# A change to a kernel

A Trainium2 kernel in raw Bass. Each change is traced through the code before it is run; then its result is given, and at the end why.

## The inputs

From the reference program:

~~~python
D_MODEL = 1024
BATCH = 1
SEQ = 1024
DEPTH = 2
DEC_BATCH = 8
DEC_SEQ = 4
PAST_LEN = 1024
PAGE_SIZE = 128
N_META = 16
N_A_LAYERS = (DEPTH + 1) // 2
N_C_LAYERS = DEPTH // 2
W_A = D_MODEL // 2
H_A = 8
DH_A = W_A // H_A
Q_BLOCK = 128
SB_BIAS_INIT = -6.0
W_B = D_MODEL // 2
POOL_WINDOWS = (2, 4, 8, 16)
POOL_GROUPS = len(POOL_WINDOWS)
POOL_GC = W_B // POOL_GROUPS
POOL_MAX = max(POOL_WINDOWS)
INNER_C = 2 * D_MODEL
H_C = 4
DH_C = INNER_C // H_C
CONV_W = 4
CHUNK = 128
EPS = 1e-6
F32 = jnp.float32
kernel_name = 'hybrid_stickbreak_pool_mlstm_decoder_step'
~~~

The reference program's inputs, by name, type and shape:

~~~text
x_prompt: float32 [1, 1024, 1024]
x_sample: float32 [8, 4, 1024]
cache_sb_k: float32 [1, 80, 128, 8, 64]
cache_sb_v: float32 [1, 80, 128, 8, 64]
page_table: int32 [8, 8]
state_pool: float32 [1, 8, 15, 512]
state_C: float32 [1, 8, 4, 512, 512]
state_n: float32 [1, 8, 4, 512]
state_m: float32 [1, 8, 4]
state_conv: float32 [1, 8, 3, 2048]
meta_tokens: float32 [16, 1024]
norm_g: float32 [2, 1024]
final_norm_g: float32 [1024]
w_in_a: float32 [1, 1024, 3072]
w_out_a: float32 [1, 1024, 1024]
sb_bias: float32 [1, 8]
w_pool: float32 [1, 4, 128, 128]
pool_scale: float32 [1, 512]
w_in_c: float32 [1, 1024, 4104]
b_gate_c: float32 [1, 8]
conv_w: float32 [1, 4, 2048]
conv_b: float32 [1, 2048]
w_q: float32 [1, 4, 512, 512]
w_k: float32 [1, 4, 512, 512]
w_v: float32 [1, 4, 512, 512]
skip_c: float32 [1, 2048]
outnorm_g: float32 [1, 2048]
w_out_c: float32 [1, 2048, 1024]
~~~

## The kernel

This version passes the check below. Parts that the changes do not touch are left out, as marked.

~~~python
from contextlib import ExitStack
import concourse.bass as bass
import numpy as np
from concourse import mybir
F32 = mybir.dt.float32
F32R = mybir.dt.float32r
I32 = mybir.dt.int32
BF16 = mybir.dt.bfloat16
ALU = mybir.AluOpType
ACT = mybir.ActivationFunctionType
P = 128
D = 1024
KD = D // P
META = 16
SEQ = 1024
B = 8
TS = 4
NS = B * TS
PROMPT = META + SEQ
R8 = 64
S0 = 32
T = PROMPT + R8
# ... lines 23 to 25 left out
WA = 512
HA = 8
DA = 64
PAIRS = HA // 2
PAST = 1024
PAGES = PAST // P
PW = (2, 4, 8, 16)
PRE = 15
# ... lines 34 to 37 left out
INNER = HC * DH
CW = 4
CP = CW - 1
KI = INNER // P
SQ = NS + META
XT = SQ + SEQ
XCH = ((0, 358), (358, 716), (716, XT))
GW = XT + NT + B + XT
NEG = -1e30
BANK = 512
# ... lines 48 to 79 left out
def tok(ap, i):
    return ap[:, META + P * i:META + P * (i + 1)] if i < NT else ap[:, PROMPT:T]
# ... lines 82 to 93 left out
class Space:
    def __init__(self, nc, ctx, stage):
        self.nc, self.ctx, self.stage, self.sems, self.place = nc, ctx, stage, [], {}
# ... lines 97 to 101 left out
    def sb(self, name, shape, dt=F32):
        self.place[name] = -(-self.nc.sbuf_base // 32) * 32
# ... lines 104 to 107 left out
    def over(self, old, name, shape, dt, skip=0):
        return self.nc.alloc_sbuf_tensor_at(f"{self.stage}_{name}", shape, dt, offset=self.place[old] + skip)
    def ps(self, name, shape):
        return self.ctx.enter_context(self.nc.psum_tensor(f"{self.stage}_{name}", shape, F32))
    def sem(self, name):
        self.sems.append(self.nc.alloc_semaphore(name=f"{self.stage}_{name}"))
        return self.sems[-1]
SBUF_TOP = 229344
XS = 4
KS = 4
WR = 3
# ... lines 119 to 137 left out
def even_input(nc, d, const, half, wcol, bias, biasN, table, x_bufs, work, vcol, prefT, xh, xl, mixT, qT, kT, v, kt, qS, kS, last_rows, pool_bufs, w, w_in, kt_out, v_out):
    u, win, wp, un, edge = pool_bufs
    with ExitStack() as ctx:
# ... lines 141 to 147 left out
        ps = s.ps("ps", [P, 8, BANK])
        const_in, landed, turned, constants_saved, g_in, edge_zero = (
            s.sem(n) for n in ("const_in", "landed", "turned", "constants_saved", "g_in", "edge_zero"))
        x_in = [s.sem(f"x_in{m}") for m in range(NT + 1)]
# ... lines 152 to 160 left out
        def x_rows(m):
# ... lines 162 to 190 left out
        def _(sp):
# ... lines 192 to 221 left out
            def store_keys(p):
                prompt, c = d["out_kp"].rearrange("l b t h c -> (l b t) (h c)"), slice(P * p, P * (p + 1))
                sp.wait_ge(side_done, 3 * p + 3)
                sp.dma_start(prompt[META:PROMPT].rearrange("(i p) c -> p i c", p=P)[:, :, c], kt[:, p % 2, 0:NT, :]).then_inc(kt_out[p % 2], 16)
                sp.dma_start(prompt[0:META, c], kt[0:META, p % 2, NT, :]).then_inc(kt_out[p % 2], 16)
# ... lines 227 to 241 left out
            sp.dma_start(prompt[META:PROMPT].rearrange("(i p) c -> p i c", p=P), v[:, 0:NT, :]).then_inc(v_out, 16)
            sp.dma_start(prompt[0:META, :], v[0:META, NT, :]).then_inc(v_out, 16)
# ... lines 244 to 246 left out
        def _(pe):
# ... lines 248 to 299 left out
            def mix_window(n, g):
# ... lines 301 to 309 left out
                pe.matmul(rest[:, SC - 736:T - 736], wp[:, g, :], sample_u(ww), start=True, stop=True).then_inc(full, 1)
# ... lines 311 to 327 left out
            def values(h):
                for i in range(NT + 1):
# ... lines 330 to 332 left out
                    for k in range(KD):
                        if i == 0 and k % VK == 0:
                            pe.wait_ge(wl_done, NF + 1 + VP * h + k // VK + 1)
                        high, low = tok(xh[:, k, :], i), tok(xl[:, k, :], i)
# ... lines 337 to 370 left out
        def _(act):
            def high(t):
                act.wait_ge(w_in[t % WR], 16 * (t // WR + 1))
# ... lines 374 to 376 left out
            def high_pieces(tiles, count, freed):
                for t in tiles:
                    act.wait_ge(w_in[t % WR], 16 * (t // WR + 1))
# ... lines 380 to 406 left out
            def squares(m):
                rows = x_rows(m)
                act.wait_ge(x_in[m], 32 if x_order[m] == NT else 16)
# ... lines 410 to 414 left out
            def high_x(m):
                i = x_order[m]
                act.wait_ge(xt_full, m + 1)
                for b in range(2):
                    k = slice(4 * b, 4 * b + 4)
                    if i < NT:
                        act.activation(xh[:, k, META + P * i:META + P * (i + 1)], x_bank(m, b), ACT.Copy).then_inc(xh_done, 1)
                    else:
                        act.activation(xh[:, k, 0:META], x_bank(m, b)[:, :, 0:META], ACT.Copy)
                        act.activation(xh[:, k, PROMPT:T], x_bank(m, b)[:, :, 0:R8], ACT.Copy).then_inc(xh_done, 1)
            act.dma_start(g_row[:, :], d["norm_g"][0:1, :].to_broadcast([P, D])).then_inc(g_in, 16)
# ... lines 426 to 444 left out
        def _(dve):
            link = chain(dve, link_s)
            def low(t):
                dve.wait_ge(wh_done, t + 1)
                dve.tensor_tensor(wl[:, t % 2], w[:, t % WR], wh[:, t % 2].bitcast(F32), ALU.subtract).then_inc(wl_done, 1)
# ... lines 450 to 456 left out
            def windows(g):
# ... lines 458 to 470 left out
                dve.tensor_tensor(win[:, 0, PRE:2 * PRE], edge[:, :], uu[:, PRE:2 * PRE], ALU.subtract).then_inc(diff_done, 1)
# ... lines 472 to 499 left out
            def mean(m):
                rows, q = x_rows(m), m % 2
                dve.wait_ge(ss_ready, m + 1)
                dve.tensor_scalar(stat[0:rows, q, 1:2], stat[0:rows, q, 0:1], 1.0 / D, EPS, ALU.mult, ALU.add).then_inc(msq_ready, 1)
# ... lines 504 to 569 left out
def attention_steps(nc, d, const, half, biasB, biasN, biasR, biasR_in, mixT, qT, kT, v, kt_out, v_out, table, kp, k_in, vp, v_in0, v_early):
# ... lines 571 to 576 left out
    with ExitStack() as ctx:
# ... lines 578 to 581 left out
        ps = s.ps("ps", [P, 8, BANK])
        z_full, tail_done, sig_done, rest_done, a_done, t_full, t_done, o_full, o_done, one_set = (
            s.sem(n) for n in ("z_full", "tail_done", "sig_done", "rest_done", "a_done", "t_full", "t_done", "o_full", "o_done", "one_set"))
# ... lines 585 to 596 left out
        def _(sp):
# ... lines 598 to 601 left out
            for b in range(B // 2):
                for h in range(HA):
                    r = 32 * (h // 2) + 8 * b + TS * (h % 2)
                    sp.dma_start(biasR[r:r + TS, 0:1], d["sb_bias"][:, h:h + 1].to_broadcast([TS, 1])).then_inc(biasR_in, 16)
# ... lines 606 to 608 left out
            for p in range(PAIRS - 1):
                sp.wait_ge(z_full, 2 * (NT + 1) * (p + 1))
# ... lines 611 to 613 left out
        def _(pe):
            def scores(g):
                p, t = GROUPS[g]
                rows = R8 if t == 0 else P
                if g >= 1:
                    pe.wait_ge(sig_done, 2 * g)
# ... lines 620 to 629 left out
                for j in range(2):
# ... lines 631 to 635 left out
                    last.then_inc(z_full, 1)
# ... lines 637 to 649 left out
            def weigh(g):
# ... lines 651 to 658 left out
                for b in blocks:
                    for j in range(2):
                        last = pe.matmul(ps[DA * j:DA * (j + 1), output_bank(2 * g + j), 0:rows], v[:, b, P * p + DA * j:P * p + DA * (j + 1)], aT[:, j, b, 0:rows],
                                         start=(b == blocks[0]), stop=(b == NT))
                        if b == NT:
                            last.then_inc(o_full, 1)
# ... lines 665 to 673 left out
        def _(act):
            def tail(n):
                p, t, j = step(n)
                act.wait_ge(z_full, n + 1)
# ... lines 678 to 683 left out
            def sigmoids(n):
                p, t, j = step(n)
                rows, L, h = META if t == 0 else P, min(keys[t], 2 * BANK), 2 * p + j
                act.wait_ge(z_full, n + 1)
# ... lines 688 to 691 left out
                act.activation(neg[0:rows, n % PN, 0:L], z, ACT.Sigmoid, bias=biasN[0:rows, h:h + 1], scale=-1.0).then_inc(sig_done, 1)
            def copy_turned(n):
                p, t, j = step(n)
                rows = META if t == 0 else P
                if n >= 2:
                    act.wait_ge(o_full, n - 1)
# ... lines 698 to 718 left out
        def _(dve):
            dve.memset(aT[:, :, NT, :], 0.0).then_inc(one_set, 1)
            dve.memset(rest[:, :, :], 1.0).then_inc(one_set, 1)
            def weights(n):
                p, t, j = step(n)
                rows, L = META if t == 0 else P, keys[t]
                dve.wait_ge(sig_done, n + 1)
# ... lines 726 to 734 left out
            def output(n):
# ... lines 736 to 739 left out
                dve.wait_ge(o_full, n + 1)
# ... lines 741 to 751 left out
def load_pages(eng, table, cache, b, j0, n, dst, sem):
# ... lines 753 to 773 left out
        done = sum(1 for f in SLOTS_FREE if n >= f)
        in_q = a >= q_at and b <= q_at + pair * done
        in_k = a >= k_at and b <= k_at + pair * done
        in_kt = a >= kt_at and b <= kt_at + 4 * 2 * (NT + 1) * P
        if not (in_q or in_k or in_kt):
            return False
    return True
# ... lines 781 to 787 stand in the diff
    units = [(BG * g + bb, f) for g in range(G) for f in (1, 0) for bb in range(BG)]
    assert KS == BG
    halves = [(g, f) for g in range(G) for f in (1, 0)]
    with ExitStack() as ctx:
# ... lines 792 to 810 stand in the diff
        @block.sync
        def _(sp):
            cache_k = d["cache_sb_k"].rearrange("l n p h c -> (l n) p (h c)")
# ... lines 814 to 822 stand in the diff
            cache_v = d["cache_sb_v"].rearrange("l n p h c -> (l n) p (h c)")
            load_first_pages(pool, table, cache_v, vp, SLOTS_FREE[-1], len(PAGE_LIST), (v_first, v_first))
            for n in range(0, PAGES, 2):
                if n:
                    pool.wait_ge(o_full, n)
                for bb in range(BG):
                    for j in PAGE_ORDER[n:n + 2]:
                        load_pages(pool, table, cache_v, BG + bb, j, 1, page_place(vp, 1, bb, j), v_last[n // HALF])
        @block.tensor
        def _(pe):
            def turn_page(u, pg):
                n = HALF * u + pg
                if pg == 0:
                    pe.wait_ge(k_in[u % KS], 16 * HALF * (u // KS + 1))
# ... lines 837 to 841 left out
            def scores(u):
# ... lines 843 to 848 left out
                if first and u >= 2 * BG:
                    pe.wait_ge(sig_done, u // BG - 1)
# ... lines 851 to 855 left out
                last.then_inc(z_full, 1)
# ... lines 857 to 870 left out
            def output(m):
# ... lines 872 to 878 left out
                if g == 0:
                    if f == 1:
                        pe.wait_ge(v_in, 16 * PAGES)
                        pe.wait_ge(v_early[0], 16 * HALF * (BG - 1))
                    else:
                        pe.wait_ge(v_early[1], 16 * (SLOTS_FREE[-1] - HALF * (BG - 1)))
# ... lines 885 to 887 left out
                for j in range(HALF * f, HALF * (f + 1)):
                    for bb in range(BG):
                        last = pe.matmul(ps[32 * bb:32 * (bb + 1), 7, :], aT[:, j, 32 * bb:32 * (bb + 1)], page_place(vp, g, bb, j)[:, 0, :], start=False, stop=(j == HALF - 1))
                    last.then_inc(o_full, 1)
# ... lines 892 to 900 left out
            for u in range(2 * B):
                for pg in range(HALF):
                    if u + 1 < 2 * B:
                        turn_page(u + 1, pg)
                scores(u)
                if u >= BG + 2 and u % BG == 2:
                    turn_weights(u // BG - 1)
                elif u >= BG + 2 and u % BG == 3:
# ... lines 909 to 917 stand in the diff
                n = HALF * u + pg
                act.wait_ge(kt_full, n + 1)
                if u >= 2 and pg == 1:
                    act.wait_ge(z_full, u - 1)
                act.activation(kT[:, u % 2, :, P * pg:P * (pg + 1)], ps[:, 4 + n % 2, :].rearrange("p (c r) -> p c r", r=P), ACT.Copy).then_inc(kt_odd, 1)
            def pages_of(m, dst):
                f = halves[m][1]
                return dst[:, BANK * f:BANK * (f + 1)], ps[:, f, :]
            def positive(m):
                act.wait_ge(z_full, BG * (m + 1))
# ... lines 928 to 933 left out
            def negative(m):
# ... lines 935 to 940 left out
                last.then_inc(sig_done, 1)
            def copy_weights(m):
                g, f = halves[m]
                if f == 1:
                    act.wait_ge(t_full, 3 * g + 1)
                    if g >= 1:
                        act.wait_ge(o_full, PAGES * (g - 1) + HALF)
                    act.activation(aN[S0:R8, :], ps[0:NS, 3, 0:P], ACT.Copy).then_inc(t_done, 1)
                elif g >= 1:
                    act.wait_ge(o_full, PAGES * g)
                act.wait_ge(t_full, 3 * g + 2 + m % 2)
                act.activation(aT[:, HALF * f:HALF * (f + 1), :], ps[:, 6, :].rearrange("p (j r) -> p j r", r=P), ACT.Copy).then_inc(t_done, 1)
            for u in range(2 * B):
                copy_key(u, 1)
                if u >= BG + 1 and u % BG == 1:
                    positive(u // BG - 1)
                copy_key(u, 3)
                if u >= BG + 1 and u % BG == 1:
# ... lines 959 to 967 stand in the diff
            dve.wait_ge(q_zero, 1)
            for c in range(PAIRS):
                for j in range(2):
                    z = qB[DA * j:DA * (j + 1), c, 0, TS * j:TS * j + 1]
                    dst = bass.AP(z.tensor, z.offset, [z.ap[0], [32 * BG, G], [32 + 8, BG], [1, TS]])
                    last = dve.tensor_copy(dst, qS[DA * j:DA * (j + 1), c, :].rearrange("p (g b t) -> p g b t", g=G, t=TS))
            last.then_inc(q_set, 1)
            dve.wait_ge(biasR_in, 16 * B // 2 * HA)
            dve.tensor_scalar(biasR[:, 1:2], biasR[:, 0:1], -1.0, None, ALU.mult).then_inc(bias_set, 1)
            link(dve.memset(rest[:, LK:LK + 1], 1.0))
            def copy_key(u, pg):
                n = HALF * u + pg
                dve.wait_ge(kt_full, n + 1)
                if u >= 2 and pg == 0:
                    dve.wait_ge(z_full, u - 1)
                dve.tensor_copy(kT[:, u % 2, :, P * pg:P * (pg + 1)], ps[:, 4 + n % 2, :].rearrange("p (c r) -> p c r", r=P)).then_inc(kt_even, 1)
            def new_scores(g):
                dve.wait_ge(z_full, 2 * BG * g + BG)
                if g >= 1:
                    dve.wait_ge(sig_done, 2 * g - 1)
                dve.tensor_tensor(zn[:, :], ps[:, 2, 0:NS], const[:, C_DEC + NS * g:C_DEC + NS * (g + 1)], ALU.add).then_inc(zn_set, 1)
            def products(m):
                c = span_of(m)
                start = 1.0 if m % 2 == 0 else rest[:, PAST // 2:PAST // 2 + 1]
                dve.wait_ge(sig_done, m + 1)
# ... lines 993 to 998 left out
            def save(g):
                dve.wait_ge(o_full, PAGES * (g + 1))
# ... lines 1001 to 1013 left out
            for u in range(2 * B):
# ... lines 1015 to 1019 left out
                    new_scores(m // 2)
                if m >= 0 and u % BG == 2:
                    products(m)
                copy_key(u, 2)
                if m >= 0 and u % BG == 2:
                    weights(m)
                if u == 3 * BG + 1:
# ... lines 1027 to 1035 stand in the diff
    "out_ks": (1, B, TS, HA, DA), "out_vs": (1, B, TS, HA, DA),
    "out_pool_p": (1, 1, PRE, WA), "out_pool_s": (1, B, PRE, WA),
    "out_C_p": (1, 1, HC, DH, DH), "out_C_s": (1, B, HC, DH, DH),
    "out_n_p": (1, 1, HC, DH), "out_n_s": (1, B, HC, DH),
    "out_m_p": (1, 1, HC), "out_m_s": (1, B, HC),
    "out_conv_p": (1, 1, CP, INNER), "out_conv_s": (1, B, CP, INNER),
}
# ... lines 1043 to 1052 left out
def load_gates(nc, sp, d, w, w_in):
    win = d["w_in_c"].rearrange("l (k p) c -> p (l k) c", p=P)
    with nc.allow_non_contiguous_dma(reason="gate weights are a few words per row"):
        for g in range(2):
            c0 = 2 * INNER + HC * g
            sp.dma_start(w[:, 0, :, S0 * g:S0 * g + HC], win[:, :, c0:c0 + HC]).then_inc(w_in[0], 16)
def load_input(sp, d, w, w_in, u):
    win = d["w_in_c"].rearrange("l (k p) c -> p (l k) c", p=P)
    c0 = P * ((u - 1) // 2) + (0 if u % 2 else INNER)
# ... lines 1062 to 1068 stand in the diff
        x, h = s.sb("x", [P, XS, D]), s.sb("h", [P, 2, D])
        sq, xn = s.sb("sq", [P, D]), s.sb("xn", [P, 2, D])
        s.skip_to(wo_at)
        s.sb("wo_a", [P, KD // 2, D])
        assert s.place["wo_a"] == wo_at
        g = s.sb("g", [P, D])
        stat = s.sb("stat", [P, 2, 2])
        wo_b = s.sb("wo_b", [P, KD // 2, D])
# ... lines 1077 to 1083 stand in the diff
        xt_full, high_done, xt_done = (s.sem(n) for n in ("xt_full", "high_done", "xt_done"))
        h_out = [s.sem("h_out0"), s.sem("h_out1")]
        block = ctx.enter_context(nc.Block())
        x_rows = d["x_prompt"].rearrange("b (i p) c -> (b i) p c", p=P)
# ... lines 1088 to 1095 stand in the diff
            return mixT[:, :, columns(i)]
        def tokl_all(i):
            return mixl[:, :, columns(i)]
        def wol_at_k(k):
# ... lines 1100 to 1110 stand in the diff
            load_gates(nc, sp, d, w, w_in)
            for u in range(1, WR):
                load_input(sp, d, w, w_in, u)
            for i in range(XS, NT):
                sp.wait_ge(h_ready, i - XS + 1)
                sp.dma_start(x[:, i % XS, :], x_rows[i]).then_inc(x_in[i % XS], 16)
            sp.wait_ge(h_ready, NT - XS + 1)
            sp.dma_start(x[0:META, 0, :], d["meta_tokens"]).then_inc(x_in[0], 16)
            sp.dma_start(x[S0:R8, 0, :], d["x_sample"].rearrange("b t c -> (b t) c")).then_inc(x_in[0], 16)
            sp.wait_ge(h_out[0], 16 * (NT // 2 + 1))
            sp.wait_ge(h_out[1], 16 * (NT // 2))
        @block.tensor
        def _(pe):
# ... lines 1124 to 1138 stand in the diff
                    for half in range(2):
                        for k in range(KD):
                            last = product(k, half)
                last.then_inc(y_full, 1)
            def turn(i):
                rows = rows_of[i]
                pe.wait_ge(xn_ready, i + 1)
# ... lines 1146 to 1159 left out
        def _(act):
# ... lines 1161 to 1168 left out
            def high(i):
                act.wait_ge(xt_full, i + 1)
                for b in range(2):
                    k = slice(4 * b, 4 * b + 4)
                    if i < NT:
                        act.activation(xh[:, k, SQ + P * i:SQ + P * (i + 1)], bank(i, b), ACT.Copy).then_inc(high_done, 1)
                    else:
                        act.activation(xh[:, k, 0:NS], bank(i, b)[:, :, S0:R8], ACT.Copy)
                        act.activation(xh[:, k, NS:SQ], bank(i, b)[:, :, 0:META], ACT.Copy).then_inc(high_done, 1)
            def high_mix(i):
                rows = rows_of[i]
# ... lines 1180 to 1190 stand in the diff
                squares(i)
                root(i)
                if i + 2 <= NT:
                    high_mix(i + 2)
                high(i)
        @block.vector
        def _(dve):
            def add(i):
# ... lines 1199 to 1202 left out
                dve.wait_ge(x_in[i % XS], 16 * (i // XS + 1) + 16 * (i == NT))
                dve.tensor_tensor(h[0:rows, q, :], x[0:rows, i % XS, :], yp[0:rows, q, :, :].rearrange("p a n -> p (a n)"), ALU.add).then_inc(h_ready, 1)
            def normalise(i):
                q, rows = i % 2, rows_of[i]
                dve.wait_ge(ss_ready, i + 1)
                dve.tensor_scalar(stat[0:rows, q, 1:2], stat[0:rows, q, 0:1], 1.0 / D, EPS, ALU.mult, ALU.add).then_inc(msq_ready, 1)
# ... lines 1209 to 1216 left out
            def low(i):
                for b in range(2):
                    k = slice(4 * b, 4 * b + 4)
                    dve.wait_ge(high_done, 2 * i + b + 1)
                    if i < NT:
                        c = slice(SQ + P * i, SQ + P * (i + 1))
                        last = dve.tensor_tensor(xl[:, k, c], bank(i, b), xh[:, k, c].bitcast(F32), ALU.subtract)
                    else:
                        dve.tensor_tensor(xl[:, k, 0:NS], bank(i, b)[:, :, S0:R8], xh[:, k, 0:NS].bitcast(F32), ALU.subtract)
                        last = dve.tensor_tensor(xl[:, k, NS:SQ], bank(i, b)[:, :, 0:META], xh[:, k, NS:SQ].bitcast(F32), ALU.subtract)
# ... lines 1227 to 1238 stand in the diff
                add(i)
                normalise(i)
                if i + 2 <= NT:
                    low_mix(i + 2)
                low(i)
        @block.gpsimd
        def _(pool):
            pool.memset(w[:, 0], 0.0).then_inc(gate_zero, 1)
            for i in range(NT + 1):
                rows = rows_of[i]
                pool.wait_ge(h_ready, i + 1)
                pool.dma_start(h_dram[i, 0:rows], h[0:rows, i % 2, :]).then_inc(h_out[i % 2], 16)
# ... lines 1251 to 1257 left out
def odd_input(nc, d, const, wcol, low, rest, mid, xh, xl, cols, metaw, decay8, gate_dram, x_dram, ca_dram, a_dram, b_dram, w, w_in, xr, hw, hwl, hwh, first, pre_out):
# ... lines 1259 to 1261 left out
    with ExitStack() as ctx:
# ... lines 1263 to 1277 left out
        ps = s.ps("ps", [P, 8, BANK])
# ... lines 1279 to 1389 left out
        def _(act):
            def high(t):
                act.wait_ge(w_in[t % WR], 16 * (t // WR + 1) + 16 * (t % WR == 0))
# ... lines 1393 to 1462 left out
        def _(dve):
            link = chain(dve, link_s)
            def low_weights(t):
# ... lines 1466 to 1468 left out
                dve.tensor_tensor(wl[:, t % 2], w[:, t % WR], wh[:, t % 2].bitcast(F32), ALU.subtract).then_inc(wl_done, 1)
# ... lines 1470 to 1503 left out
            def low_first():
                for k in range(KH):
                    dve.wait_ge(whv0, k + 1)
                    dve.tensor_tensor(hwl[:, 0, k, :], hw[:, 0, k, :], hwh[:, 0, k, :].bitcast(F32), ALU.subtract).then_inc(wlv0, 1)
# ... lines 1508 to 1579 left out
def heads(nc, d, const, cols, metaw, decay8, gate_dram, x_dram, ca_dram, num_dram, a_dram, b_dram, mv, den, mid_at, low_at, xr, w, wl, wh, first, pre_out, ahead, ahead_in, ahead_high, tail):
# ... lines 1581 to 1584 left out
    with ExitStack() as ctx:
# ... lines 1586 to 1615 left out
        xl, xh = s.over("xr", "xl", [P, KH, XT], F32R), s.over("kz", "xh", [P, KH, XT], F32R)
# ... lines 1617 to 1624 left out
        ps = s.ps("ps", [P, 8, BANK])
        c_in, ub_in, ws_in, n_in, wq_in = (s.sem(n) for n in ("c_in", "ub_in", "ws_in", "n_in", "wq_in"))
        x_in, wv_in, wk_in = first
# ... lines 1628 to 1668 left out
        def _(sp):
            def load_x(e):
                sp.wait_ge(v_full, NV * e)
                sp.dma_start(xr[:, :, :], head_tokens(x_dram, e)).then_inc(x_in, 16)
# ... lines 1673 to 2089 left out
        def _(dve):
# ... lines 2091 to 2183 left out
            def low_scores(e, c):
                x, n = (c + 2) % 3, (NT + 2) * e
                if c == 0:
                    dve.wait_ge(sh_done, n + 1)
                    dve.tensor_tensor(sTl[0:NS, 0, 0:NS], sT[0:NS, 0, 0:NS], sTh[0:NS, 0, 0:NS].bitcast(F32), ALU.subtract).then_inc(sl_done, 1)
                    dve.wait_ge(sh_done, n + 2)
                    dve.tensor_tensor(sTl[0:SQ, 1, :], sT[0:SQ, 1, :], sTh[0:SQ, 1, :].bitcast(F32), ALU.subtract).then_inc(sl_done, 1)
                dve.wait_ge(sh_done, n + c + 3)
                dve.tensor_tensor(sTl[:, x, :], sT[:, x, :], sTh[:, x, :].bitcast(F32), ALU.subtract).then_inc(sl_done, 1)
            def low_keys(e, c):
                dve.wait_ge(kh_done, NT * e + c + 1)
                dve.scalar_tensor_tensor(kwl[:, c % 2, :], ps[:, 1, :], hcol(Q_STATE, c, e), kwh[:, c % 2, :].bitcast(F32), ALU.mult, ALU.subtract).then_inc(kl_done, 1)
# ... lines 2196 to 2332 left out
WA_K = 4
HA_K = 2
def odd_output(nc, d, const, cols, h_dram, num_dram, a_dram, b_dram, mid_at, ahead, ahead_in, tail):
    with ExitStack() as ctx:
        s = Space(nc, ctx, "post")
        wo_b, woh_b = s.sb("wo_b", [P, KI - WA_K, D]), s.sb("woh_b", [P, KI - HA_K, D], F32R)
# ... lines 2339 to 2342 left out
        s.sb("wo_a", [P, WA_K + HA_K, D])
# ... lines 2344 to 2354 left out
        wo_a, wol_a, woh_a = ahead[3:]
        wol_b = s.over("wo_b", "wol_b", [P, KI - WA_K, D], F32R)
        ol = [s.over(f"a{j}", f"ol{j}", [P, KI, P], F32R) for j in range(2)]
        oh = [s.over(f"b{j}", f"oh{j}", [P, KI, P], F32R) for j in range(2)]
        ps = s.ps("ps", [P, 8, BANK])
        wo_in = [s.sem(f"wo_in{j}") for j in range((KI - WA_K) // 2)]
# ... lines 2361 to 2363 left out
        woh_done, wol_done, hn_done, t_full, t_done, o_done, oh_done, ol_done = (
            s.sem(n) for n in ("woh_done", "wol_done", "hn_done", "t_full", "t_done", "o_done", "oh_done", "ol_done"))
# ... lines 2366 to 2384 left out
        def place(i):
# ... lines 2386 to 2392 left out
        def wo_at(k):
            return wo_a[:, k, :] if k < WA_K else wo_b[:, k - WA_K, :]
        def wol_at(k):
            return wol_a[:, k, :] if k < WA_K else wol_b[:, k - WA_K, :]
        @block.sync
        def _(sp):
            def load(i):
                j, (_, c) = i % 2, rows_at(i)
                sp.wait_ge(t_full, HC * (2 if i == 1 else place(i - 2) + 1))
# ... lines 2402 to 2422 left out
            for j in range((KI - WA_K) // 2):
                k = slice(WA_K + 2 * j, WA_K + 2 * j + 2)
                sp.dma_start(wo_b[:, 2 * j:2 * j + 2, :], src_w[:, k, :]).then_inc(wo_in[j], 16)
# ... lines 2426 to 2428 left out
            sp.dma_start(g[:, :], d["final_norm_g"].rearrange("(o c) -> o c", o=1).to_broadcast([P, D])).then_inc(g_in, 16)
# ... lines 2430 to 2434 left out
        def _(pool):
            yp = d["out_yp"].rearrange("b (i p) c -> (b i) p c", p=P)
# ... lines 2437 to 2443 left out
        def _(pe):
# ... lines 2445 to 2454 left out
            def project(i, half):
# ... lines 2456 to 2463 left out
                for k in range(KI):
                    if half == 0:
                        pe.wait_ge(ol_done, HC * i + k // KH + 1)
                    high, low = oh[i % 2][:, k, :], ol[i % 2][:, k, :]
# ... lines 2468 to 2480 left out
            def sample_raw(k):
                pe.wait_ge(wo_in[(k - WA_K) // 2], 16)
# ... lines 2483 to 2490 left out
            def project_first():
                for k in range(KI):
# ... lines 2493 to 2497 left out
                        sample_groups("high", 0)
                        sample_groups("low", 0)
                    elif k == 10:
                        sample_groups("high", 2)
                        sample_groups("low", 2)
                    if k >= HA_K:
                        pe.wait_ge(wol_done, k - HA_K + 1)
                    pe.wait_ge(ol_done, k // KH + 1)
                    high, low = oh[0][:, k, :], ol[0][:, k, :]
# ... lines 2507 to 2525 left out
        def _(act):
# ... lines 2527 to 2532 left out
            def high_output(i, e):
                rows, _ = rows_at(i)
                k = slice(KH * e, KH * (e + 1))
                act.wait_ge(o_done, HC * place(i) + e + 1)
                act.activation(oh[i % 2][:, k, 0:rows], a[i % 2][:, k, 0:rows], ACT.Copy).then_inc(oh_done, 1)
            def high_weights(k):
                if k == HA_K:
                    heads_stored(act)
                if k >= WA_K and k % 2 == 0:
                    act.wait_ge(wo_in[(k - WA_K) // 2], 16)
                act.activation(woh_at(k), wo_at(k), ACT.Copy).then_inc(woh_done, 1)
# ... lines 2544 to 2551 left out
            def root(i):
                rows, _ = rows_at(i)
                j = place(i) % 2
                act.wait_ge(msq_done, place(i) + 1)
# ... lines 2556 to 2589 left out
        def _(dve):
# ... lines 2591 to 2605 left out
            def low_output(i, e):
# ... lines 2607 to 2609 left out
                dve.tensor_tensor(ol[j][:, k, 0:rows], a[j][:, k, 0:rows], oh[j][:, k, 0:rows].bitcast(F32), ALU.subtract).then_inc(ol_done, 1)
# ... lines 2611 to 2616 left out
            def low_weights(k):
                dve.wait_ge(woh_done, k - HA_K + 1)
                if k >= WA_K:
                    dve.wait_ge(raw_used, (k - WA_K) // 2 + 1)
                dve.tensor_tensor(wol_at(k), wo_at(k), woh_at(k).bitcast(F32), ALU.subtract).then_inc(wol_done, 1)
# ... lines 2622 to 2635 left out
            def finish(i):
# ... lines 2637 to 2639 left out
                dve.tensor_scalar(stat[0:rows, j, 1:2], stat[0:rows, j, 0:1], 1.0 / D, EPS, ALU.mult, ALU.add).then_inc(msq_done, 1)
# ... lines 2641 to 2674 left out
def program(nc, d, h_dram, gate_dram, x_dram, ca_dram, a_dram, b_dram, num_dram):
    with ExitStack() as ctx:
        s = Space(nc, ctx, "all")
        const = s.sb("const", [P, C_W])
        half = s.sb("half", [P, 2 * P], BF16)
        vcol, wcol, biasB, biasN = s.sb("vcol", [P, V_ROWS]), s.sb("wcol", [P, W_KINDS, KI]), s.sb("biasB", [P, HA]), s.sb("biasN", [P, HA])
        biasR, biasR_in = s.sb("biasR", [P, 2]), s.sem("biasR_in")
# ... lines 2682 to 2684 left out
        w_in = [s.sem(f"w_in{j}") for j in range(WR)]
        we_in, k_in = ([s.sem(f"{n}{j}") for j in range(r)] for n, r in (("we_in", WR), ("k_in", KS)))
        v_in, v_early = s.sem("v_in"), [s.sem("v_early0"), s.sem("v_early1")]
        wo_in = [s.sem(f"wo_a_in{j}") for j in range(KD // 2)]
# ... lines 2689 to 2691 left out
        first = [s.sem(n) for n in ("x_in", "wv_in", "wk_in")]
        pre_out = [[s.sem(f"{n}{j}") for j in range(2)] for n in ("x_out", "ca_out", "a_out", "b_out")] + [s.sem(n) for n in ("rows_out", "whv0", "wlv0")]
        ahead_in = [s.sem(n) for n in ("num_in0", "a_in0", "b_in0", "wo_in")]
        ahead_high = s.sem("ahead_high")
        tail = ([s.sem(f"cs_out{j}") for j in range(CSR)], [s.sem("num_out0"), s.sem("num_out1")], s.sem("c_out"), s.sem("n_out"), s.sem("snum_out"), s.sem("last_out"))
        with ExitStack() as ctx_x:
            sx = Space(nc, ctx_x, "x")
            xnT = sx.sb("xnT", [P, KD, T])
            xe, xh = sx.over("xnT", "xe", [P, KD, T], F32R), sx.over("xnT", "xh", [P, KD, XT], F32R)
            kp = xnT.rearrange("p k t -> p (k t)")[:, 0:KS * PAGES // 2 * WA].rearrange("p (s j c) -> p s j c", s=KS, c=WA)
            with ExitStack() as ctx0:
                s0 = Space(nc, ctx0, "even")
                mixT = s0.sb("mixT", [P, KD, T])
                prefT = s0.sb("prefT", [P, 4, B * PRE])
                qS, kS = (s0.sb(n, [P, PAIRS, NS]) for n in ("qS", "kS"))
                last_rows, table = s0.sb("last_rows", [PRE, WA]), s0.sb("table", [1, B * PAGES], I32)
                with ExitStack() as ctx_v:
                    sv = Space(nc, ctx_v, "val")
                    v = sv.sb("v", [P, NT + 1, WA])
                    with ExitStack() as ctx_q:
                        sq = Space(nc, ctx_q, "qk")
                        qT, kT, kt = sq.sb("qT", [P, PAIRS, T]), sq.sb("kT", [P, PAIRS, T]), sq.sb("kt", [P, 2, NT + 1, P])
                        with ExitStack() as ctx_l:
                            sl = Space(nc, ctx_l, "lo")
                            sl.sb("room", [P, KD, T])
                            xl = sl.over("room", "xl", [P, KD, T], F32R)
# ... lines 2718 to 2724 left out
                            even_input(nc, d, const, half, wcol, biasB, biasN, table, x_bufs, work, vcol, prefT, xe, xl, mixT, qT, kT, v, kt, qS, kS, last_rows, pool_bufs, w, we_in, kt_out, v_out)
                        vpages = nc.alloc_sbuf_tensor_at("all_vpages", [P, len(SLOTS), WA], F32, offset=sq.place["qT"])
                        vmore = nc.alloc_sbuf_tensor_at("all_vmore", [P, PAGES, WA], F32, offset=sv.place["v"])
                        vp = (vp0, vpages, vmore)
                        assert page_slots_free(sq.place["qT"], sq.place["kT"], sq.place["kt"])
                        attention_steps(nc, d, const, half, biasB, biasN, biasR, biasR_in, mixT, qT, kT, v, kt_out, v_out, table, kp, k_in, vp, v_in, v_early)
                    with ExitStack() as ctx2:
# ... lines 2732 to 2738 stand in the diff
                    woh = s3.over("xl_room", "woh", [P, KD, D], F32R)
# ... lines 2740 to 2746 stand in the diff
                    xr_at, hw_at = mid_at, mid_at + 4 * KH * XT
                    num_at, a_at, b_at, wo_at = (mid_at + 4 * INNER * n for n in range(4))
                    xr = nc.alloc_sbuf_tensor_at("all_xr", [P, KH, XT], F32, offset=xr_at)
                    hw = nc.alloc_sbuf_tensor_at("all_hw", [P, 2, KH, DH], F32, offset=hw_at)
                    hwl = nc.alloc_sbuf_tensor_at("all_hwl", [P, 2, KH, DH], F32R, offset=hw_at)
                    hwh = nc.alloc_sbuf_tensor_at("all_hwh", [P, 2, KH, DH], F32R, offset=hw_at + 4 * 2 * KH * DH)
                    assert hw_at + 4 * 2 * KH * DH + 4 * KH * DH <= mid_at + 4 * 10 * XT
                    ahead = (nc.alloc_sbuf_tensor_at("all_num0", [P, INNER], F32, offset=num_at),
                             nc.alloc_sbuf_tensor_at("all_a0", [P, KI, P], F32, offset=a_at),
                             nc.alloc_sbuf_tensor_at("all_b0", [P, KI, P], F32, offset=b_at),
# ... lines 2757 to 2763 stand in the diff
                low = s1.sb("low", [P, 8 * XT])
                assert s1.place["low"] == s3.place["xl_room"]
                mid = s1.sb("mid", [P, 11 * XT])
                assert s1.place["mid"] == mid_at
                low_at = s1.place["low"]
                odd_input(nc, d, const, wcol, low, rest, mid, xh, xl, cols, metaw, decay8, gate_dram, x_dram, ca_dram, a_dram, b_dram,
                          w, w_in, xr, hw, hwl, hwh, first, pre_out)
        heads(nc, d, const, cols, metaw, decay8, gate_dram, x_dram, ca_dram, num_dram, a_dram, b_dram, mv, den, mid_at, low_at, xr, hw, hwl, hwh, first, pre_out, ahead, ahead_in, ahead_high, tail)
        odd_output(nc, d, const, cols, h_dram, num_dram, a_dram, b_dram, mid_at, ahead, ahead_in, tail)
def kernel(**inputs):
# ... lines 2774 to 2781 left out
        return nc.dram_tensor(name, shape, F32, kind="Internal").ap()
    h_dram, gate_dram, num_dram = internal("h_dram", (NT + 1, P, D)), internal("gate_dram", (HC, GW)), internal("num_dram", (NT + 1, P, INNER))
# ... lines 2784 to 2787 left out
~~~

## The check

Each version is built for the chip and then run in the instruction-level simulator with its race detector on. The run must end, and the outputs must be finite and agree with the reference within bounds. A version can fail by a data race, a semaphore race, a deadlock, NaN or inf, wrong values, a read of memory that it has not written, or a refusal by the build. The simulator fills memory that was never written with NaN and refuses most reads of bytes that still belong to an earlier tile.

## Change 1, to the kernel above

~~~diff
--- before.py
+++ after.py
@@ -781,7 +781,7 @@
 def load_first_pages(eng, table, cache, vp, n0, n1, sems):
     for bb, j in PAGE_LIST[n0:n1]:
         load_pages(eng, table, cache, bb, j, 1, page_place(vp, 0, bb, j), sems[0 if j >= HALF_PAGES else 1])
-def decode_attention(nc, d, const, biasR, biasR_in, mixT, qS, kS, v, table, kp, k_in, vp, v_in, v_early, wo_in):
+def decode_attention(nc, d, const, biasR, biasR_in, mixT, qS, kS, v, table, kp, k_in, vp, v_in, v_early, wo_raw, mixl, wo_in, first_wo, ps):
     G, BG = 2, B // 2
     HALF = PAGES // 2
     LK = PAST + NS
@@ -792,19 +792,19 @@
         s = Space(nc, ctx, "dec")
         qB = s.sb("qB", [P, PAIRS, B, HA * TS])
         kT = s.sb("kT", [P, 2, PAIRS, HALF * P])
-        wo_a = s.over("kT", "wo_a", [P, KD // 2, D], F32)
+        woh, wol, mh = first_wo(s.place["kT"], s.place["qB"])
         zn = s.sb("zn", [P, NS])
         pos, neg, a = s.sb("pos", [P, LK]), s.sb("neg", [P, LK]), s.sb("a", [P, LK])
         rest = s.sb("rest", [P, LK + 1])
         aT = s.sb("aT", [P, PAGES, P])
         aN = s.sb("aN", [R8, P])
         oS = s.sb("oS", [P, WA])
-        ps = s.ps("ps", [P, 8, BANK])
         q_zero, q_set, bias_set = (s.sem(n) for n in ("q_zero", "q_set", "bias_set"))
         v_first, v_last = s.sem("v_first"), [s.sem("v_last0"), s.sem("v_last1")]
         kt_even, kt_odd = s.sem("kt_even"), s.sem("kt_odd")
         kt_full, z_full, zn_set, sig_done, link_s, a_done, t_full, t_done, o_full, o_saved, ot_full, o_done = (
             s.sem(n) for n in ("kt_full", "z_full", "zn_set", "sig_done", "link", "a_done", "t_full", "t_done", "o_full", "o_saved", "ot_full", "o_done"))
+        mh_set, ml_set, woh_set, wol_set = (s.sem(n) for n in ("mh_set", "ml_set", "woh_set", "wol_set"))
         block = ctx.enter_context(nc.Block())
         def span_of(m):
             return slice(PAST // 2, LK) if m % 2 == 0 else slice(0, PAST // 2)
@@ -814,9 +814,9 @@
             for u, (b, f) in enumerate(units[KS:], KS):
                 sp.wait_ge(z_full, u - KS + 1)
                 load_pages(sp, table, cache_k, b, HALF * f, HALF, kp[:, u % KS], k_in[u % KS])
-            sp.wait_ge(z_full, 2 * B)
-            for j in range(2):
-                sp.dma_start(wo_a[:, 2 * j:2 * j + 2, :], d["w_out_a"].rearrange("l (k p) c -> p (l k) c", p=P)[:, 2 * j:2 * j + 2, :]).then_inc(wo_in[j], 16)
+            for j in range(KD // 2):
+                sp.wait_ge(z_full, 2 * B - KS + 1 + j)
+                sp.dma_start(wo_raw[:, 2 * j:2 * j + 2, :], d["w_out_a"].rearrange("l (k p) c -> p (l k) c", p=P)[:, 2 * j:2 * j + 2, :]).then_inc(wo_in[j], 16)
         @block.gpsimd
         def _(pool):
             pool.memset(qB[:, :, :, :], 0.0).then_inc(q_zero, 1)
@@ -909,9 +909,21 @@
                     output(u // BG - 1)
                 if u == 3 * BG:
                     turn_output(0)
+            def product(k):
+                pe.wait_ge(wol_set, k + 1)
+                if k == 0:
+                    pe.wait_ge(ml_set, 1)
+                    pe.wait_ge(sig_done, 4)
+                for half in range(2):
+                    out, c = ps[:, half, :], slice(BANK * half, BANK * (half + 1))
+                    pe.matmul(out, mh[:, k, :], woh[:, k, c], start=(k == 0), stop=False)
+                    pe.matmul(out, mh[:, k, :], wol[:, k, c], start=False, stop=False)
+                    pe.matmul(out, tok(mixl[:, k, :], 0), woh[:, k, c], start=False, stop=False)
             turn_weights(3)
             output(3)
+            product(0)
             turn_output(1)
+            product(1)
         @block.scalar
         def _(act):
             def copy_key(u, pg):
@@ -959,9 +971,20 @@
                     negative(u // BG - 1)
                 if u >= BG + 3 and u % BG == 3:
                     copy_weights(u // BG - 1)
+            def high_weights(k):
+                if k % 2 == 0:
+                    act.wait_ge(wo_in[k // 2], 16)
+                if k == 0:
+                    act.wait_ge(o_full, PAGES + 2)
+                act.activation(woh[:, k, :], wo_raw[:, k, :], ACT.Copy).then_inc(woh_set, 1)
             positive(3)
             negative(3)
+            act.activation(mh[:, :, :], mixT[:, :, META:META + P], ACT.Copy).then_inc(mh_set, 1)
+            high_weights(0)
+            high_weights(1)
             copy_weights(3)
+            high_weights(2)
+            high_weights(3)
         @block.vector
         def _(dve):
             link = chain(dve, link_s)
@@ -1027,9 +1050,14 @@
                     outputs(0)
             products(3)
             weights(3)
+            dve.wait_ge(mh_set, 1)
+            dve.tensor_tensor(mixl[:, :, META:META + P], mixT[:, :, META:META + P], mh[:, :, :].bitcast(F32), ALU.subtract).then_inc(ml_set, 1)
+            for k in range(KD // 2):
+                dve.wait_ge(woh_set, k + 1)
+                dve.tensor_tensor(wol[:, k, :], wo_raw[:, k, :], woh[:, k, :].bitcast(F32), ALU.subtract).then_inc(wol_set, 1)
             save(1)
             outputs(1)
-    return wo_a, s.place["kT"]
+    return s.place["kT"], mh
 _OUTS = {
     "out_yp": (1, SEQ, D), "out_ys": (B, TS, D),
     "out_kp": (1, 1, PROMPT, HA, DA), "out_vp": (1, 1, PROMPT, HA, DA),
@@ -1062,7 +1090,7 @@
     sp.dma_start(w[:, u % WR], win[:, :, c0:c0 + P]).then_inc(w_in[u % WR], 16)
 def head_tokens(t, e):
     return t.rearrange("(h k) p c -> h p k c", k=KH)[e]
-def norm1_stage(nc, d, const, mixT, mixl, woh, xh, xl, h_dram, w, w_in, wo_a, wo_at, wo_in):
+def norm1_stage(nc, d, const, mixT, mixl, woh, xh, xl, h_dram, w, w_in, wo_raw, mh0, wo_at, wo_in, ps):
     XS = 4
     with ExitStack() as ctx:
         s = Space(nc, ctx, "norm1")
@@ -1077,7 +1105,7 @@
         wol_a, wol_b = s.over("wo_a", "wol_a", [P, KD // 2, D], F32R), s.over("wo_b", "wol_b", [P, KD // 2, D], F32R)
         mh = s.sb("mh", [P, 2, KD, P], F32R)
         mh_done, ml_done, woh_done, wol_done = (s.sem(n) for n in ("mh_done", "ml_done", "woh_done", "wol_done"))
-        yp, tp = s.ps("yp", [P, 2, 2, BANK]), s.ps("tp", [P, 2, 2, BANK])
+        yp, tp = (ps[:, c:c + 4, :].rearrange("p (a b) n -> p a b n", b=2) for c in (0, 4))
         x_in = [s.sem(f"x_in{j}") for j in range(XS)]
         g_in, y_full, h_ready, gate_zero = (s.sem(n) for n in ("g_in", "y_full", "h_ready", "gate_zero"))
         ss_ready, msq_ready, rms_ready, rstd_ready, xn_ready = (s.sem(n) for n in ("ss_ready", "msq_ready", "rms_ready", "rstd_ready", "xn_ready"))
@@ -1088,8 +1116,6 @@
         rows_of = [P] * NT + [R8]
         def bank(i, b):
             return tp[:, i % 2, b, :].rearrange("p (k r) -> p k r", r=P)
-        def wo_at_k(k):
-            return wo_a[:, k, :] if k < KD // 2 else wo_b[:, k - KD // 2, :]
         def columns(i):
             return slice(META + P * i, META + P * (i + 1)) if i < NT else slice(PROMPT, T)
         def tok_all(i):
@@ -1100,11 +1126,7 @@
             return wol_a[:, k, :] if k < KD // 2 else wol_b[:, k - KD // 2, :]
         @block.sync
         def _(sp):
-            for j in range(2, KD // 2):
-                sp.dma_start(wo_b[:, 2 * j - 4:2 * j - 2, :], d["w_out_a"].rearrange("l (k p) c -> p (l k) c", p=P)[:, 2 * j:2 * j + 2, :]).then_inc(wo_in[j], 16)
-                if j == 2:
-                    sp.dma_start(x[:, 0, :], x_rows[0]).then_inc(x_in[0], 16)
-            for i in range(1, XS):
+            for i in range(XS):
                 sp.dma_start(x[:, i, :], x_rows[i]).then_inc(x_in[i], 16)
             sp.dma_start(g[:, :], d["norm_g"][1:2, :].to_broadcast([P, D])).then_inc(g_in, 16)
             sp.wait_ge(gate_zero, 1)
@@ -1124,15 +1146,17 @@
             def project(i):
                 q, rows = i % 2, rows_of[i]
                 def product(k, half):
-                    high, low = mh[:, q, k, 0:rows], tok(mixl[:, k, :], i)
+                    high, low = (mh0[:, k, :] if i == 0 else mh[:, q, k, 0:rows]), tok(mixl[:, k, :], i)
                     out, c = yp[0:rows, q, half, :], slice(BANK * half, BANK * (half + 1))
                     pe.matmul(out, high, woh[:, k, c], start=(k == 0), stop=False)
                     pe.matmul(out, high, wol_at_k(k)[:, c], start=False, stop=False)
                     return pe.matmul(out, low, woh[:, k, c], start=False, stop=(k == KD - 1))
-                pe.wait_ge(ml_done, i + 1)
+                if i >= 1:
+                    pe.wait_ge(ml_done, i)
                 if i == 0:
-                    for k in range(KD):
-                        pe.wait_ge(wol_done, k + 1)
+                    for k in range(2, KD):
+                        if k >= KD // 2:
+                            pe.wait_ge(wol_done, k - KD // 2 + 1)
                         for half in range(2):
                             last = product(k, half)
                 else:
@@ -1180,11 +1204,10 @@
                 if i >= 2:
                     act.wait_ge(y_full, i - 1)
                 act.activation(mh[:, i % 2, :, 0:rows], tok_all(i), ACT.Copy).then_inc(mh_done, 1)
-            high_mix(0)
-            for k in range(KD):
+            for k in range(KD // 2, KD):
                 if k % 2 == 0:
                     act.wait_ge(wo_in[k // 2], 16)
-                act.activation(woh[:, k, :], wo_at_k(k), ACT.Copy).then_inc(woh_done, 1)
+                act.activation(woh[:, k, :], wo_raw[:, k, :], ACT.Copy).then_inc(woh_done, 1)
                 if k == 5:
                     high_mix(1)
             for i in range(NT + 1):
@@ -1227,12 +1250,11 @@
                 last.then_inc(xt_done, 1)
             def low_mix(i):
                 rows = rows_of[i]
-                dve.wait_ge(mh_done, i + 1)
+                dve.wait_ge(mh_done, i)
                 dve.tensor_tensor(tokl_all(i), tok_all(i), mh[:, i % 2, :, 0:rows].bitcast(F32), ALU.subtract).then_inc(ml_done, 1)
-            low_mix(0)
-            for k in range(KD):
-                dve.wait_ge(woh_done, k + 1)
-                dve.tensor_tensor(wol_at_k(k), wo_at_k(k), woh[:, k, :].bitcast(F32), ALU.subtract).then_inc(wol_done, 1)
+            for k in range(KD // 2, KD):
+                dve.wait_ge(woh_done, k - KD // 2 + 1)
+                dve.tensor_tensor(wol_at_k(k), wo_raw[:, k, :], woh[:, k, :].bitcast(F32), ALU.subtract).then_inc(wol_done, 1)
                 if k == 6:
                     low_mix(1)
             for i in range(NT + 1):
@@ -2732,7 +2754,15 @@
                         s2 = Space(nc, ctx2, "paged")
                         s2.sb("vpages", [P, len(SLOTS), WA])
                         assert s2.place["vpages"] == sq.place["qT"]
-                        wo_a, wo_a_at = decode_attention(nc, d, const, biasR, biasR_in, mixT, qS, kS, v, table, kp, k_in, vp, v_in, v_early, wo_in)
+                        mixl = s0.over("mixT", "mixl", [P, KD, T], F32R)
+                        wo_raw = nc.alloc_sbuf_tensor_at("all_wo_raw", [P, KD, D], F32, offset=sx.place["xnT"])
+                        assert kp.shape == (P, KS, PAGES // 2, WA) and KS * PAGES // 2 * WA == KD * D
+                        def first_wo(wol_at, mh_at):
+                            return (nc.alloc_sbuf_tensor_at("all_woh0", [P, KD // 2, D], F32R, offset=sv.place["v"]),
+                                    nc.alloc_sbuf_tensor_at("all_wol0", [P, KD // 2, D], F32R, offset=wol_at),
+                                    nc.alloc_sbuf_tensor_at("all_mh0", [P, KD, P], F32R, offset=mh_at))
+                        ps = s0.ps("ps", [P, 8, BANK])
+                        wo_a_at, mh0 = decode_attention(nc, d, const, biasR, biasR_in, mixT, qS, kS, v, table, kp, k_in, vp, v_in, v_early, wo_raw, mixl, wo_in, first_wo, ps)
                 with ExitStack() as ctx3:
                     s3 = Space(nc, ctx3, "norm")
                     s3.sb("xl_room", [P, KD, XT])
@@ -2740,7 +2770,7 @@
                     xl_at = s0.place["mixT"] - 4 * NS
                     assert xl_at >= sx.place["xnT"] + 4 * KD * XT
                     xl = nc.alloc_sbuf_tensor_at("norm_xl", [P, KD, T], F32R, offset=xl_at)
-                    mixl = s0.over("mixT", "mixl", [P, KD, T], F32R)
+                    assert s3.place["xl_room"] == sv.place["v"]
                     rest = nc.alloc_sbuf_tensor_at("norm_rest", [P, 1136], F32, offset=s0.place["prefT"])
                     assert s0.place["prefT"] + 4 * 1136 <= s3.place["xl_room"]
                     mid_at = -(-nc.sbuf_base // 32) * 32
@@ -2757,7 +2787,7 @@
                              nc.alloc_sbuf_tensor_at("all_wo_a", [P, WA_K, D], F32, offset=wo_at),
                              nc.alloc_sbuf_tensor_at("all_wol_a", [P, WA_K, D], F32R, offset=wo_at),
                              nc.alloc_sbuf_tensor_at("all_woh_a", [P, HA_K, D], F32R, offset=wo_at + 4 * WA_K * D))
-                    norm1_stage(nc, d, const, mixT, mixl, woh, xh, xl, h_dram, w, w_in, wo_a, wo_a_at, wo_in)
+                    norm1_stage(nc, d, const, mixT, mixl, woh, xh, xl, h_dram, w, w_in, wo_raw, mh0, wo_a_at, wo_in, ps)
             with ExitStack() as ctx1:
                 s1 = Space(nc, ctx1, "low")
                 s1.skip_to(s3.place["xl_room"])
~~~

### Trace

1. The hunks, in order.
- `decode_attention` takes `wo_raw, mixl, first_wo, ps`.
- `woh` lies over `v`, `wol` over `kT`, `mh` over `qB`. The local `ps` goes. New semaphores are `mh_set, ml_set, woh_set, wol_set`.
- SP loads four `wo_raw` pieces, over `xnT`/`kp`, each after `z_full >= 13 + j`.
- PE gains `product(0)` and `product(1)` into banks 0 and 1.
- ACT gains the `mh` copy and `high_weights(0..3)`.
- DVE gains the `mixl` subtract and `wol[0..3]`.
- `norm1_stage`: `yp, tp` become views of the shared `ps`. The `wo_b` loads go, tile 0 resumes at k = 2, and the `ml_done`, `mh_done`, `woh_done`, `wol_done` counts shift.
- `program`: the allocations, and `ps` opened in `s0`.

2. Does `wo_raw` overwrite keys still in use? A `kp` slot is 4·512 = 2048 floats, and `wo_raw[:, 2j:2j+2, :]` is 2·1024 = 2048 floats, so piece j is slot j. The last tenant of slot j is unit u = 12 + j. `scores(u)` raises `z_full` to u + 1 = 13 + j, which equals `2 * B - KS + 1 + j`: 13 for j = 0, 16 for j = 3. `turn_page(u, ·)` precedes `scores(u)` on PE, and the Trainium skill, "TensorE: Matmul & The Clock Gate", states that matmuls start and end in program order. The increment sits on a matmul. The `k_in` loads of the slot were awaited in `turn_page`. The slot is free when the DMA starts.

3. Does `mh` over `qB` clash? `qB` is 4·8·32 = 1024 floats and `mh` is 8·128 = 1024. The printed reader of `qB` can only be `scores`. ACT runs `positive(3)` first, with `act.wait_ge(z_full, BG * (m + 1))` = 16, so all scores are done. The source `mixT[:, :, 16:144]` was written in the attention block. The sample columns written by `outputs` are left out; `tok` places samples at `PROMPT:T`, disjoint from 16:144.

4. `mixl` over `mixT`. DVE waits `mh_set >= 1`, so the ACT read of those columns has finished before the in-place subtract. PE reads `mh` and `mixl` after `ml_set >= 1`, which also covers `mh_set`.

5. `wol` over `kT`. `kT` is 2·4·512 = 4096 floats and `wol` is 4·1024. DVE waits `woh_set >= k + 1`, raised by ACT after its `z_full >= 16` wait, so PE's reads of `kT` are over. The `copy_key` writes were consumed by those scores.

6. Does `woh` over `v` land on bytes still being read? `woh` covers floats 0..4095 of `v`, exactly `vmore` (`PAGES * WA` = 4096) and `v[:, 0:8, :]`. The block `v[:, NT]` starts at 4096 and is untouched. So the question is who reads `vmore`, which is `vp[2]`, and when. The only guard is `act.wait_ge(o_full, PAGES + 2)` = 10.

7. Counting `o_full`. `output(m)` increments once per j, four per call: 4, 8, 12, 16 after outputs 0..3. `save(g)` waiting `PAGES * (g + 1)` agrees. A value of 10 means group 0 is finished and two pages of group 1 (output 2, j = 4, 5) have been read. Six pages of group 1, times four batches, are still to be read when `woh` is written.

8. Who fills `vmore`? The name `v_in` with `pe.wait_ge(v_in, 16 * PAGES)` matches eight pages for g = 0. The pool then reloads for group 1: `pool.wait_ge(o_full, n)` for n = 2, 4, 6, and the n = 0 round has no wait. Group 1 needs 32 page places and takes them in rounds of eight. Rounds n = 2, 4, 6 reuse places that group 0 has just freed. Round n = 0 loads eight pages, j = `PAGE_ORDER[0:2]` for four batches, at once, into places that group 0 does not use in this block. Eight pages is the size of `vmore`. Those pages are the first two that output 2 reads, and they are finished at `o_full` = 8 + 2 = 10. The wait value fits this reading exactly. `page_place` and `PAGE_ORDER` are left out, so the mapping itself cannot be confirmed from the printed lines. If `vmore` held group 0 pages refilled in a later round, the write would race with `output(2)` or `output(3)`.

9. PSUM banks 0 and 1. They hold scores (`ps[:, f, :]`), read by `positive` and `negative`. `product(0)` waits `sig_done >= 4`, raised by the last instruction of `negative(3)`, after `positive(3)` on ACT. Bank 2 (`new_scores`), bank 3, banks 4 and 5, bank 6 and bank 7 are other banks. `start=(k == 0)` clears bits only in the bank written, per the Trainium skill, "PSUM — Partial Sum Buffer", so bank 7's `start=False` chain is unharmed. The bank that `turn_output(1)` writes between `product(0)` and `product(1)` is left out; a write to bank 0 or 1 would spoil the sum.

10. Deadlock? ACT: `high_weights(0)` needs `wo_in[0]` (`z_full` 13) and `o_full` 10. `output(2)` is issued at u = 15, ahead of anything depending on it; its `copy_weights(2)` stands at u = 15 on ACT, before the tail. Then `copy_weights(3)` needs `t_full` from `turn_weights(3)`, which needs `weights(3)`, issued on DVE before the `mh_set` wait. `high_weights(2)`, `(3)` need `wo_in[1]` only. DVE: `wol[0..3]` need ACT only, then `save(1)` needs `o_full` 16 from `output(3)`. PE: `product(0)` needs `wol_set` 1, `turn_output(1)` needs `save(1)`, `product(1)` needs `wol_set` 2. No cycle forms. Each `wo_in[j]` carries one DMA and is awaited at 16.

11. `norm1_stage` data. `yp[:, 0, half]` is bank `half`, the banks that `product` used. k runs 2..7 with `start` false and `stop` at k = 7, so all eight k are summed once. `woh[:, 2:4]` is at `xl_room`, asserted equal to `v`'s place. `wol_a` is at `wo_at`, `kT`'s old place. Both were written under the names `all_woh0` and `all_wol0` and are now read as `woh` and `wol_a`. These are raw fixed-offset aliases with the same dtype, and the bytes are written. The Trainium skill does not say how aliases are tracked by name.

12. Is `mh0` overwritten early? It sits just below `wo_at`, where `x, h, sq, xn` may reach. Order of allocation is `x` first and `xn` last. `h`, `sq` and `xn` are written only after `add(0)`, which follows `y_full` 1, the end of tile 0's matmuls. Only `x` loads early. `x` begins after `xl_room` (8·1072 floats), and whether it reaches `qB`'s place depends on `len(SLOTS)`, left out. `x` is 4096 floats at the low end, while `qB` follows `v` (4608) and all of `vpages`.

13. `wo_raw` against `xh`, both over `xnT`. `high(0)` waits `xt_full` 1, after `y_full` 1, which needed `wol_done` 4, so every raw read is done.

14. Shifted counts. `high_mix(1)` gives `mh_done` 1, and `low_mix(1)` waits 1. `project(1)` waits `ml_done` 1, and `project(8)` waits 8 after eight `low_mix` calls. `woh_done` for k = 4..7 is 1..4, and `wol_done` likewise. `x_in` increments are unchanged. The removed `wo_in` loads are replaced by step 2's.

15. Build. `s0.ps` takes all eight banks after the attention block has released its own. `s0` closes with `ctx0`, before `odd_input` allocates. Operand forms (ACT Copy to F32R, subtract with `.bitcast(F32)`) have same-partition SBUF inputs and one bank per matmul.

16. Weighing. No printed line gives a certain fault. The possible ones, in order: the `woh` write over `vmore` (race), the cross-name reads in step 11, and the unseen bank of `turn_output(1)`. The riskiest new access is the `woh` write, closed by `act.wait_ge(o_full, PAGES + 2)` on the count of step 8. The forecast is a pass.

Verdict before the run: it passes the check (chance of passing: 66 in 100).

### Result

The version read memory that it had not written, or went out of bounds.

~~~text
RuntimeError: Attempt to read data for sbuf tensor norm_woh_8085 (id: 74) accessed memory that's potentially conflicting with
  - all_woh0_5903 (line 2761, 
~~~

## Trying a fix

The message, cut after "line 2761", says that a read through `norm_woh` meets bytes held by `all_woh0`. `high_weights` writes k = 0..3 through `all_woh0`. Tile 0 then resumes at `for k in range(2, KD)` and reads k = 2 through `norm_woh`, which `woh = s3.over("xl_room", "woh", ...)` makes at the same address. Before the change, `norm1_stage` wrote all eight k by that name itself. Step 11 saw the aliases but wrongly took equal bytes and dtype as enough. `wol_a` over `all_wol0` is the same slip. The repair can carry the writing handles into `norm1_stage`: a full-width `woh` serves both stages without selecting a handle per k, and `wol` replaces `wol_a`. `wo_raw`, `mixl`, `mh0` and `ps` already travel as handles.

~~~diff
--- before.py
+++ after.py
@@ -1058,5 +1058,5 @@
             save(1)
             outputs(1)
-    return s.place["kT"], mh
+    return s.place["kT"], woh, wol, mh
 _OUTS = {
     "out_yp": (1, SEQ, D), "out_ys": (B, TS, D),
@@ -1091,5 +1091,5 @@
 def head_tokens(t, e):
     return t.rearrange("(h k) p c -> h p k c", k=KH)[e]
-def norm1_stage(nc, d, const, mixT, mixl, woh, xh, xl, h_dram, w, w_in, wo_raw, mh0, wo_at, wo_in, ps):
+def norm1_stage(nc, d, const, mixT, mixl, woh, wol_a, xh, xl, h_dram, w, w_in, wo_raw, mh0, wo_at, wo_in, ps):
     XS = 4
     with ExitStack() as ctx:
@@ -1103,5 +1103,5 @@
         stat = s.sb("stat", [P, 2, 2])
         wo_b = s.sb("wo_b", [P, KD // 2, D])
-        wol_a, wol_b = s.over("wo_a", "wol_a", [P, KD // 2, D], F32R), s.over("wo_b", "wol_b", [P, KD // 2, D], F32R)
+        wol_b = s.over("wo_b", "wol_b", [P, KD // 2, D], F32R)
         mh = s.sb("mh", [P, 2, KD, P], F32R)
         mh_done, ml_done, woh_done, wol_done = (s.sem(n) for n in ("mh_done", "ml_done", "woh_done", "wol_done"))
@@ -2759,13 +2759,12 @@
                         assert kp.shape == (P, KS, PAGES // 2, WA) and KS * PAGES // 2 * WA == KD * D
                         def first_wo(wol_at, mh_at):
-                            return (nc.alloc_sbuf_tensor_at("all_woh0", [P, KD // 2, D], F32R, offset=sv.place["v"]),
+                            return (nc.alloc_sbuf_tensor_at("all_woh0", [P, KD, D], F32R, offset=sv.place["v"]),
                                     nc.alloc_sbuf_tensor_at("all_wol0", [P, KD // 2, D], F32R, offset=wol_at),
                                     nc.alloc_sbuf_tensor_at("all_mh0", [P, KD, P], F32R, offset=mh_at))
                         ps = s0.ps("ps", [P, 8, BANK])
-                        wo_a_at, mh0 = decode_attention(nc, d, const, biasR, biasR_in, mixT, qS, kS, v, table, kp, k_in, vp, v_in, v_early, wo_raw, mixl, wo_in, first_wo, ps)
+                        wo_a_at, woh, wol0, mh0 = decode_attention(nc, d, const, biasR, biasR_in, mixT, qS, kS, v, table, kp, k_in, vp, v_in, v_early, wo_raw, mixl, wo_in, first_wo, ps)
                 with ExitStack() as ctx3:
                     s3 = Space(nc, ctx3, "norm")
                     s3.sb("xl_room", [P, KD, XT])
-                    woh = s3.over("xl_room", "woh", [P, KD, D], F32R)
                     xl_at = s0.place["mixT"] - 4 * NS
                     assert xl_at >= sx.place["xnT"] + 4 * KD * XT
@@ -2788,5 +2787,5 @@
                              nc.alloc_sbuf_tensor_at("all_wol_a", [P, WA_K, D], F32R, offset=wo_at),
                              nc.alloc_sbuf_tensor_at("all_woh_a", [P, HA_K, D], F32R, offset=wo_at + 4 * WA_K * D))
-                    norm1_stage(nc, d, const, mixT, mixl, woh, xh, xl, h_dram, w, w_in, wo_raw, mh0, wo_a_at, wo_in, ps)
+                    norm1_stage(nc, d, const, mixT, mixl, woh, wol0, xh, xl, h_dram, w, w_in, wo_raw, mh0, wo_a_at, wo_in, ps)
             with ExitStack() as ctx1:
                 s1 = Space(nc, ctx1, "low")
~~~

Every high and low weight is now written and read through one handle, so the named conflict and its `wol_a` twin go. No address, wait or count moves. The full-width `woh` spans 8192 floats, inside `xl_room`'s 8576, and decode still writes only its first 4096. What remains is a fault later in `norm1_stage` that the first one hid, such as the bank likely used by `turn_output(1)`. The shifted counts recount correctly, so a pass is likely. Chance of passing: 85 in 100.

The patched version passed the check.

The run confirms that carrying `woh` and `wol` as handles clears the refusal; the `wol_a` half was not run alone, and the patched version was not run on a chip. The patch only quiets the check: addresses, waits and instructions stay as they were, and equal bytes are read. It adds no order and gives up no part of the change. `turn_output(1)` is called in `decode_attention`, before the refused read, so a clash on its bank would not be "a fault later in `norm1_stage`". The lines that give its bank, and those that map pages to `vmore`, are left out; that neither does harm rests on the passing run.

## Why change 1 failed

The deciding rule comes from the check and the message: bytes last written under one tensor may not, by most reads, be read under another. Before the change, `norm1_stage` wrote the rows that it read under its own names, and `wo_a` was returned as a handle.

Only the checker objects: `assert s3.place["xl_room"] == sv.place["v"]` makes the addresses equal, and dtype and the 4096-byte step per k match.

The trace in hindsight. Step 11 stood on the fault and let it go with "These are raw fixed-offset aliases with the same dtype, and the bytes are written." It assumed that written bytes are readable under any name. The check's own text says that most reads of bytes still belonging to an earlier tile are refused. The code showed the contrast in `return s.place["kT"], mh`, which hands on `mh` and drops `woh` and `wol`.

Step 16's "No printed line gives a certain fault" is therefore false: this read occurs on every schedule and outranks the `vmore` race. The patched version keeps `act.wait_ge(o_full, PAGES + 2)` and `turn_output(1)` unchanged, and the simulator reported neither. Step 3's "printed reader of `qB`" was an inference; no printed line reads `qB`. The same step's claim that the `mixT` source "was written in the attention block" has no printed line behind it either, and `even_input` takes `mixT` too.

To carry over. When a change moves the writer of a buffer into an earlier stage, check that the later reader holds the same tensor handle or a view of it. A new `over` or `alloc_sbuf_tensor_at` at the same offset must have each range written under its own name before it is read, or the simulator refuses most such reads.
